# A change to a kernel

A Trainium2 kernel in Tile for eight cores. Each change is traced through the code before it is run; then its result is given, and at the end why.

## The inputs

From the reference program:

~~~python
D_MODEL = 2048
BATCH = 1
SEQ = 512
DEPTH = 1
HEAD_DIM = 128
CONV_WIDTH = D_MODEL // 2
CONV_GROUPS = CONV_WIDTH // HEAD_DIM
DIL_PAIRS = ((128, 1), (512, 4), (2048, 16))
N_DIL = len(DIL_PAIRS)
HEADS_PER_DIL = (D_MODEL // 2) // HEAD_DIM
N_PAT_HEADS = N_DIL * HEADS_PER_DIL
ATTN_OUT_WIDTH = HEADS_PER_DIL * HEAD_DIM
MIX_WIDTH = CONV_WIDTH + ATTN_OUT_WIDTH
QKV_WIDTH = N_PAT_HEADS * HEAD_DIM
PROJ_WIDTH = 3 * CONV_WIDTH + 3 * QKV_WIDTH
SPLITS = [CONV_WIDTH, 2 * CONV_WIDTH, 3 * CONV_WIDTH,
          3 * CONV_WIDTH + QKV_WIDTH, 3 * CONV_WIDTH + 2 * QKV_WIDTH]
D_FF = 256 * (-(-(8 * D_MODEL) // (3 * 256)))
N_BUCKETS = 32
MAX_DISTANCE = 2048
BLK = 128
LN_EPS = 1e-5
ALPHA = (2 * DEPTH) ** 0.25
BETA = (8 * DEPTH) ** -0.25
kernel_name = "hybrid_conv_dilated_attn_deepnorm_layer"
_drawn_inputs = setup_float32
def setup_float32(seed: int = 0) -> dict:
    key = jax.random.key(0)
    ks = jax.random.split(key, 13)
    f32 = jnp.float32
    col_scale = jnp.concatenate([
        jnp.full((CONV_WIDTH,), BETA, f32),
        jnp.ones((2 * CONV_WIDTH + 2 * QKV_WIDTH,), f32),
        jnp.full((QKV_WIDTH,), BETA, f32)])
    return {
        "x": jax.random.normal(ks[0], (BATCH, SEQ, D_MODEL), f32),
        "w_in": jax.random.normal(ks[1], (DEPTH, D_MODEL, PROJ_WIDTH), f32) * (D_MODEL ** -0.5) * col_scale,
        "conv_mix_w": jax.random.normal(ks[2], (DEPTH, 3, CONV_WIDTH), f32) * (3 ** -0.5),
        "w_out": jax.random.normal(ks[3], (DEPTH, MIX_WIDTH, D_MODEL), f32) * (MIX_WIDTH ** -0.5) * BETA,
        "ln1_g": 1.0 + 0.02 * jax.random.normal(ks[4], (DEPTH, D_MODEL), f32),
        "ln1_b": 0.02 * jax.random.normal(ks[5], (DEPTH, D_MODEL), f32),
        "w_up": jax.random.normal(ks[6], (DEPTH, D_MODEL, 2 * D_FF), f32) * (D_MODEL ** -0.5) * BETA,
        "ffn_conv_w": jax.random.normal(ks[7], (DEPTH, 3, 2 * D_FF), f32) * (3 ** -0.5),
        "ffn_conv_b": 0.02 * jax.random.normal(ks[8], (DEPTH, 2 * D_FF), f32),
        "w_down": jax.random.normal(ks[9], (DEPTH, D_FF, D_MODEL), f32) * (D_FF ** -0.5) * BETA,
        "ln2_g": 1.0 + 0.02 * jax.random.normal(ks[10], (DEPTH, D_MODEL), f32),
        "ln2_b": 0.02 * jax.random.normal(ks[11], (DEPTH, D_MODEL), f32),
        "rel_bias": 0.2 * jax.random.normal(ks[12], (N_BUCKETS, N_PAT_HEADS), f32),
    }
def setup_float32(seed=0):
    import zlib
    import numpy as np
    out = dict(_drawn_inputs(seed))
    spreads = {}
    factors = {'ln1_g': 7.775,
     'ln1_b': 7.433,
     'ffn_conv_b': 8.0,
     'ln2_g': 8.202,
     'ln2_b': 8.328,
     'rel_bias': 8.0}
    for name, (base, spread) in spreads.items():
        noise = np.random.default_rng([zlib.crc32(name.encode()), seed]).standard_normal(out[name].shape)
        drawn = base * np.exp(spread * noise) if base else spread * noise
        out[name] = __import__('jax').numpy.asarray(drawn.astype(out[name].dtype))
    for name, factor in factors.items():
        out[name] = (out[name] * factor).astype(out[name].dtype)
    return out
def setup_inputs():
    return {k: jnp.asarray(v).astype(jnp.bfloat16) for k, v in setup_float32(0).items()}
~~~

## The kernel

This version passes the check below. Lines that stand in the diff are not repeated here, as marked.

~~~python
import math
import ml_dtypes
import numpy as np
import concourse.bass as bass
from concourse import mybir
ALL = [list(range(8))]
BF = mybir.dt.bfloat16
F32 = mybir.dt.float32
ALU = mybir.AluOpType
ACT = mybir.ActivationFunctionType
AX = mybir.AxisListType
D = 2048
S = 512
HALF = 256
HD = 128
DILS = (1, 4, 16)
DFF = 5632
FC = DFF // 8
KT = D // 128
ALPHA = 2.0 ** 0.25
SCALE = HD ** -0.5
EPS = 1e-5
NEG = -1e30
def input_shard_spec():
    return {}
def _bucket(dist):
    n = np.maximum(dist, 1).astype(np.float32)
    large = 16 + (np.log(n / 16) / math.log(2048 / 16) * 16).astype(np.int32)
    large = np.minimum(large, 31)
    return np.where(dist < 16, dist, large).astype(np.int32)
def _onehot():
    m = np.zeros((33, 3, 640), np.float32)
    dist = 511 - np.arange(640)
    for g, dil in enumerate(DILS):
        ok = (dist >= 0) & (dist % dil == 0) & (dist // dil <= 128)
        b = _bucket(np.clip(dist, 0, None))
        for j in range(640):
            m[b[j] if ok[j] else 32, g, j] = 1.0
    return m.astype(ml_dtypes.bfloat16)
# ... lines 40 to 118 stand in the diff
                base = part * DFF
                nc.sync.dma_start(
                    cwr[11 * t + r0:11 * t + r0 + 5, :],
                    s_[bass.ds(pid * FC + base, 640)].rearrange("(i c) -> i c", c=128),
                )
                nc.sync.dma_start(
# ... lines 125 to 142 stand in the diff
                dst = xT[:, kk * 8:kk * 8 + 8, t * 128:(t + 1) * 128]
                if kk == 0:
# ... lines 145 to 190 stand in the diff
                nc.tensor.matmul(
# ... lines 192 to 217 stand in the diff
                spans.append((g, k0, off))
                off += 128 * (n + 1 - k0)
            W = off
            s_sb = T([128, 1280], F32, O_S, f"s_sb{n}")
            for g, k0, o in spans:
                w = 128 * (n + 1 - k0)
                ps = psum("s")
                nc.tensor.matmul(
                    ps[:, 0:w], qk[2 * g][:, n * 128:(n + 1) * 128], qk[2 * g + 1][:, k0 * 128:(n + 1) * 128],
                    start=True, stop=True,
                )
                nc.vector.tensor_tensor(s_sb[:, o:o + w], ps[:, 0:w], strips[:, g, 512 - w:512], ALU.add)
            st = sp.tile([128, 4], F32, tag="attst", bufs=2, name="attst")
            nc.vector.reduce_max(st[:, 0:1], s_sb[:, 0:W], axis=AX.X, negate=True)
            P = T([128, 1280], BF, O_S + 5120 + 2560 * (n % 2), f"P{n}")
# ... lines 233 to 248 stand in the diff
                    py[:], V[:, kb, g * 128:(g + 1) * 128], PT[:, i * 128:(i + 1) * 128],
                    start=i == 0, stop=i == len(blocks) - 1,
# ... lines 251 to 362 stand in the diff
            for tap in (1, 0):
                nc.vector.scalar_tensor_tensor(
# ... lines 365 to 400 stand in the diff
~~~

## The check

Each version is built for the chip and then run in the instruction-level simulator with its race detector on. The run must end, and the outputs must be finite and agree with the reference within bounds. A version can fail by a data race, a semaphore race, a deadlock, NaN or inf, wrong values, a read of memory that it has not written, or a refusal by the build. The simulator fills memory that was never written with NaN and refuses most reads of bytes that still belong to an earlier tile. Tile gives a tile its slot at its first write; tiles of one tag take their slots in the order in which the code first writes them, while other ready work may be reordered; a deadlock over slots is found when the kernel is built.

## Change 1, to the kernel above

~~~diff
--- before.py
+++ after.py
@@ -40,79 +40,92 @@
 def kernel(tc, ins, outs):
     nc = tc.nc
     out = outs[0]
+    x, w_in, w_up = ins["x"], ins["w_in"], ins["w_up"]
     pid = nc.sync.partition_id()
-    x = ins["x"]
-    w_in = ins["w_in"]
-    w_up = ins["w_up"]
+    ET = mybir.EngineType
+    SYNC = mybir.DependencyInfo(mybir.DependencyClass.Sync, mybir.DependencyReason.DATA)
+    def after(later, earlier):
+        tc.add_manual_dep(later.ins, earlier.ins.name, SYNC, reason="paces the weight loads")
+    bf16 = ml_dtypes.bfloat16
     onehot_d = nc.inline_tensor(_onehot(), name="onehot_c")
-    ident_d = nc.inline_tensor(np.eye(128).astype(ml_dtypes.bfloat16), name="ident_c")
-    flip_d = nc.inline_tensor(np.eye(128)[::-1].copy().astype(ml_dtypes.bfloat16), name="flip_c")
+    ident_d = nc.inline_tensor(np.eye(128).astype(bf16), name="ident_c")
+    flip_d = nc.inline_tensor(np.eye(128)[::-1].copy().astype(bf16), name="flip_c")
     p = np.arange(128)
-    blk = ((p[:, None] // 4) == (p[None, :] // 4)).astype(np.float32) / D
+    blk = ((p[:, None] // 8) == (p[None, :] // 8)).astype(np.float32) / D
     blk_d = nc.inline_tensor(blk, name="blk_c")
-    sel = np.zeros((16, 4, 128), np.float32)
+    sel = np.zeros((32, 4, 128), np.float32)
     for i in range(4):
-        for c in range(4):
-            sel[4 * i + c, i, c::4] = 1.0
-    sel_d = nc.inline_tensor(sel.astype(ml_dtypes.bfloat16), name="sel_c")
+        for c in range(8):
+            sel[8 * i + c, i, c::8] = 1.0
+    sel_d = nc.inline_tensor(sel.astype(bf16), name="sel_c")
     scr = nc.dram_tensor("bias_scr", [3, 640], BF)
+    O_WIN, O_XT, O_WUP, O_HT, O_R1, O_WOUT = 0, 49152, 65536, 110592, 126976, 143360
+    O_STRIP = O_WOUT + 8192
+    O_QK = O_STRIP + 3072
+    O_V = O_QK + 6144
+    O_CV = O_V + 3072
+    O_Y = O_CV + 5152
+    O_S = O_Y + 2048
+    O_PART = O_S + 5120 + 2 * 2560 + 2560
+    O_MISC = O_PART + 2 * 4096
+    O_FF = O_QK
+    O_UB = O_WOUT
+    MAIN = O_MISC
     with (
         tc.sbuf_pool(name="main", bufs=1) as mp,
         tc.sbuf_pool(name="small", bufs=1) as sp,
         tc.psum_pool(name="ps", bufs=1) as pp,
+        tc.manual_schedule(engines={ET.PE, ET.DVE, ET.Activation, ET.Pool, ET.SP}),
     ):
         def T(shape, dt, off, name):
             return mp.tile(shape, dt, name=name, offset=off)
         def psum(tag, shape=(128, 512), dt=F32):
             n = {"mm": 3, "s": 2, "pt": 1, "y": 1, "misc": 1}[tag]
             return pp.tile(list(shape), dt, tag=tag, bufs=n, name="ps_" + tag)
-        O_WIN, O_XT, O_WUP, O_HT, O_R1, O_WOUT = 0, 49152, 65536, 110592, 126976, 135168
-        O_STRIP, O_QK, O_V, O_CV, O_Y, O_S = 143360, 146432, 152576, 155648, 160800, 162848
-        O_PART, O_GB, O_XR, O_H1, O_Z = 175648, 179744, 183840, 185888, 187936
-        O_UB = O_WOUT
-        O_FF = 146496
-        xs = []
-        for t in range(4):
-            xt_ = T([128, D], BF, O_WUP + 4096 * t, f"xs{t}")
-            nc.sync.dma_start(xt_[:], x[0, t * 128:(t + 1) * 128, :])
-            xs.append(xt_)
-        ident = sp.tile([128, 128], BF, name="ident")
-        nc.scalar.dma_start(ident[:], ident_d[:, :])
-        flip = sp.tile([128, 128], BF, name="flip")
-        nc.scalar.dma_start(flip[:], flip_d[:, :])
         def wload(tile, base):
-            nc.sync.dma_start(
+            return nc.sync.dma_start(
                 tile,
                 w_in[0, :, bass.ds(pid * 128 + base, 128)].rearrange("(k p) c -> p k c", p=128),
             )
+        xs = [T([128, D], BF, O_WUP + 4096 * t, f"xs{t}") for t in range(4)]
         wq = [T([128, KT, 128], BF, O_WIN + 4096 * i, f"wq{i}") for i in range(6)]
         wv = T([128, 3, KT, 128], BF, O_WIN + 4096 * 6, "wv")
         wc = [T([128, KT, 128], BF, O_WIN + 4096 * (9 + i), f"wc{i}") for i in range(3)]
-        for g in range(3):
-            wload(wq[2 * g][:], 3072 + g * 1024)
-            wload(wq[2 * g + 1][:], 6144 + g * 1024)
+        ident = sp.tile([128, 128], BF, name="ident")
+        nc.scalar.dma_start(ident[:], ident_d[:, :])
+        def xload(t):
+            nc.sync.dma_start(xs[t][:], x[0, t * 128:(t + 1) * 128, :])
+        xload(0)
+        xload(1)
+        wload(wq[0][:], 3072)
+        xload(2)
+        xload(3)
         oh = T([33, 3, 640], BF, O_PART, "oh")
         nc.scalar.dma_start(oh[:], onehot_d[:, :, :])
+        flip = sp.tile([128, 128], BF, name="flip")
+        nc.scalar.dma_start(flip[:], flip_d[:, :])
+        wload(wq[1][:], 6144)
         tbl = sp.tile([33, 3], BF, name="tbl")
         nc.vector.memset(tbl[32:33, :], NEG)
         with nc.allow_non_contiguous_dma(reason="32 table entries"):
             for g in range(3):
                 nc.sync.dma_start(tbl[0:32, g:g + 1], ins["rel_bias"][:, bass.ds(pid + g * 8, 1)])
+        for g in (1, 2):
+            wload(wq[2 * g][:], 3072 + g * 1024)
+            wload(wq[2 * g + 1][:], 6144 + g * 1024)
         for g in range(3):
             wload(wv[:, g], 9216 + g * 1024)
         for i in range(3):
             wload(wc[i][:], 1024 * (0, 2, 1)[i])
-        wout = T([128, 2, D], BF, O_WOUT, "wout")
-        for i in range(2):
-            nc.sync.dma_start(wout[:, i, :], ins["w_out"][0, bass.ds(pid * 128 + 1024 * i, 128), :])
         blk_s = sp.tile([128, 128], F32, name="blk")
-        nc.scalar.dma_start(blk_s[:], blk_d[:, :])
-        sel_s = sp.tile([16, 4, 128], BF, name="sel")
-        nc.scalar.dma_start(sel_s[:], sel_d[:, :, :])
-        gbr = sp.tile([16, 512], BF, name="gbr")
+        nc.gpsimd.dma_start(blk_s[:], blk_d[:, :])
+        sel_s = sp.tile([32, 4, 128], BF, name="sel")
+        nc.gpsimd.dma_start(sel_s[:], sel_d[:, :, :])
+        gbr = sp.tile([32, 256], BF, name="gbr")
         for i, n in enumerate(("ln1_g", "ln1_b", "ln2_g", "ln2_b")):
-            nc.sync.dma_start(gbr[4 * i:4 * i + 4, :], ins[n][0, :].rearrange("(c f) -> c f", c=4))
+            nc.gpsimd.dma_start(gbr[8 * i:8 * i + 8, :], ins[n][0, :].rearrange("(c f) -> c f", c=8))
         cwr = sp.tile([47, 128], BF, name="cwr")
+        nc.sync.dma_start(cwr[44:47, :], ins["conv_mix_w"][0, :, bass.ds(pid * 128, 128)])
         srcs = [ins["ffn_conv_w"][0, t, :] for t in range(3)] + [ins["ffn_conv_b"][0, :]]
         for t, s_ in enumerate(srcs):
             for part, r0 in ((0, 0), (1, 6)):
@@ -125,18 +138,19 @@
                     cwr[11 * t + 5:11 * t + 6, 64 * part:64 * part + 64],
                     s_[bass.ds(pid * FC + base + 640, 64)].unsqueeze(0),
                 )
-        nc.sync.dma_start(cwr[44:47, :], ins["conv_mix_w"][0, :, bass.ds(pid * 128, 128)])
-        xres = [T([128, 512], BF, O_XR + 1024 * h, f"xres{h}") for h in range(2)]
-        for h in range(2):
-            for t in range(2):
-                nc.sync.dma_start(
-                    xres[h][64 * t:64 * t + 64, :],
-                    x[0, bass.ds(pid * 16 + h * HALF + t * 128, 16), :].rearrange("p (c f) -> (p c) f", c=4),
-                )
+        wout = T([128, 2, D], BF, O_WOUT, "wout")
+        for i in range(2):
+            nc.sync.dma_start(wout[:, i, :], ins["w_out"][0, bass.ds(pid * 128 + 1024 * i, 128), :])
+        xres = [sp.tile([128, 256], BF, name=f"xres{t}") for t in range(4)]
+        for t in range(4):
+            nc.sync.dma_start(
+                xres[t][:], x[0, bass.ds(pid * 16 + t * 128, 16), :].rearrange("p (c f) -> (p c) f", c=8)
+            )
         xT = T([128, KT, S], BF, O_XT, "xT")
-        for t in range(4):
+        qk = [T([128, S], BF, O_QK + 1024 * i, f"qk{i}") for i in range(6)]
+        def xpose(t):
             for kk in range(2):
-                pt = psum("mm", (128, 8, 128), BF)
+                pt = psum("s", (128, 8, 128), BF)
                 for j in range(8):
                     k = kk * 8 + j
                     nc.tensor.transpose(pt[:, j, :], xs[t][:, k * 128:(k + 1) * 128], ident[:])
@@ -145,46 +159,69 @@
                     nc.vector.tensor_copy(dst, pt[:])
                 else:
                     nc.scalar.copy(dst, pt[:])
-        bvec = sp.tile([1, 3, 640], BF, name="bvec")
+        def evict_qk(i, ps):
+            if i % 2 == 0:
+                nc.scalar.mul(qk[i][:], ps[:], SCALE)
+            else:
+                nc.vector.tensor_copy(qk[i][:], ps[:])
+        def proj_qk(i):
+            ps = psum("mm")
+            for k in range(KT):
+                nc.tensor.matmul(ps[:], wq[i][:, k, :], xT[:, k, :], start=k == 0, stop=k == KT - 1)
+            evict_qk(i, ps)
+        xpose(0)
+        xpose(1)
+        ps0 = psum("mm")
+        def proj_q0(t):
+            sl = slice(t * 128, (t + 1) * 128)
+            for k in range(KT):
+                nc.tensor.matmul(ps0[:, sl], wq[0][:, k, :], xT[:, k, sl], start=k == 0, stop=k == KT - 1)
+        proj_q0(0)
+        proj_q0(1)
+        xpose(2)
+        proj_q0(2)
+        xpose(3)
+        proj_q0(3)
+        evict_qk(0, ps0)
+        bvec = T([1, 3, 640], BF, O_PART + 3840, "bvec")
         for g in range(3):
             for hh in range(2):
-                ps = psum("misc", (1, 320))
+                ps = psum("s", (1, 320))
                 nc.tensor.matmul(ps[:], tbl[:, g:g + 1], oh[:, g, hh * 320:(hh + 1) * 320], start=True, stop=True)
                 nc.vector.tensor_copy(bvec[:, g, hh * 320:(hh + 1) * 320], ps[:])
-        nc.sync.dma_start(scr[:, :].unsqueeze(0), bvec[:])
+        nc.gpsimd.dma_start(scr[:, :].unsqueeze(0), bvec[:])
         strips = T([128, 3, 512], BF, O_STRIP, "strips")
         rows = T([128, 3, 512], BF, O_S, "rows")
-        nc.sync.dma_start(rows[:], bass.AP(scr, 0, [[1, 128], [640, 3], [1, 512]]))
+        nc.gpsimd.dma_start(rows[:], bass.AP(scr, 0, [[1, 128], [640, 3], [1, 512]]))
+        proj_qk(1)
+        proj_qk(2)
         for g in range(3):
-            ps = psum("misc")
+            ps = psum("s")
             nc.tensor.matmul(ps[:], flip[:], rows[:, g, :], start=True, stop=True)
             nc.vector.tensor_copy(strips[:, g, :], ps[:])
-        GB = T([128, 4, 512], BF, O_GB, "GB")
+        proj_qk(3)
+        GB = sp.tile([128, 4, 256], BF, name="GB")
         for i in range(4):
-            ps = psum("misc")
+            ps = psum("misc", (128, 256))
             nc.tensor.matmul(ps[:], sel_s[:, i, :], gbr[:], start=True, stop=True)
             nc.scalar.copy(GB[:, i, :], ps[:])
+        mhalf = sp.tile([128, 1], F32, name="mhalf")
+        nc.gpsimd.memset(mhalf[:], -0.5)
+        epsv = sp.tile([128, 2], F32, name="epsv")
+        nc.gpsimd.memset(epsv[:, 0:1], 0.0)
+        nc.gpsimd.memset(epsv[:, 1:2], EPS)
+        proj_qk(4)
+        proj_qk(5)
         cw = sp.tile([128, 47], F32, name="cw")
         ps = psum("misc", (128, 48), BF)
         nc.tensor.transpose(ps[:, 0:47], cwr[:], ident[0:47, 0:47])
         nc.vector.tensor_copy(cw[:], ps[:, 0:47])
-        mhalf = sp.tile([128, 1], F32, name="mhalf")
-        nc.gpsimd.memset(mhalf[:], -0.5)
-        qk = [T([128, S], BF, O_QK + 1024 * i, f"qk{i}") for i in range(6)]
         V = T([128, 4, 384], BF, O_V, "V")
         u_sb = T([128, S], BF, O_CV, "u_sb")
         tcv = T([128, S + 8], F32, O_CV + 1024, "tcv")
         ccv = T([128, S], F32, O_CV + 1024 + 2080, "ccv")
         yT = [T([128, S], BF, O_Y + 1024 * i, f"yT{i}") for i in range(2)]
-        nc.gpsimd.memset(tcv[:, 0:2], 0.0)
-        for i in range(6):
-            ps = psum("mm")
-            for k in range(KT):
-                nc.tensor.matmul(ps[:], wq[i][:, k, :], xT[:, k, :], start=k == 0, stop=k == KT - 1)
-            if i % 2 == 0:
-                nc.scalar.mul(qk[i][:], ps[:], SCALE)
-            else:
-                nc.vector.tensor_copy(qk[i][:], ps[:])
+        nc.vector.memset(tcv[:, 0:2], 0.0)
         def v_tile(t):
             ps = psum("mm")
             for k in range(KT):
@@ -192,26 +229,25 @@
                     ps[:, 0:384], xT[:, k, t * 128:(t + 1) * 128], wv[:, :, k, :], start=k == 0, stop=k == KT - 1
                 )
             nc.scalar.copy(V[:, t, :], ps[:, 0:384])
-        def conv_half(h):
+        def conv(i, h):
             lo, hi = h * HALF, (h + 1) * HALF
-            pss = []
-            for i in range(3):
-                ps = psum("mm")
-                for k in range(KT):
-                    nc.tensor.matmul(ps[:, 0:HALF], wc[i][:, k, :], xT[:, k, lo:hi], start=k == 0, stop=k == KT - 1)
-                if i == 0:
-                    nc.scalar.copy(u_sb[:, lo:hi], ps[:, 0:HALF])
-                elif i == 1:
-                    nc.vector.tensor_tensor(tcv[:, 2 + lo:2 + hi], u_sb[:, lo:hi], ps[:, 0:HALF], ALU.mult)
-                    c_ = ccv[:, lo:hi]
-                    nc.vector.tensor_scalar(c_, tcv[:, lo:hi], cw[:, 44:45], None, ALU.mult)
-                    for tap in (1, 2):
-                        nc.vector.scalar_tensor_tensor(
-                            c_, tcv[:, lo + tap:hi + tap], cw[:, 44 + tap:45 + tap], c_, ALU.mult, ALU.add
-                        )
-                else:
-                    nc.vector.tensor_tensor(yT[0][:, lo:hi], ccv[:, lo:hi], ps[:, 0:HALF], ALU.mult)
-        def attention(n):
+            ps = psum("mm")
+            for k in range(KT):
+                nc.tensor.matmul(ps[:, 0:HALF], wc[i][:, k, :], xT[:, k, lo:hi], start=k == 0, stop=k == KT - 1)
+            if i == 0:
+                nc.scalar.copy(u_sb[:, lo:hi], ps[:, 0:HALF])
+            elif i == 1:
+                nc.vector.tensor_tensor(tcv[:, 2 + lo:2 + hi], u_sb[:, lo:hi], ps[:, 0:HALF], ALU.mult)
+                c_ = ccv[:, lo:hi]
+                nc.vector.tensor_scalar(c_, tcv[:, lo:hi], cw[:, 44:45], None, ALU.mult)
+                for tap in (1, 2):
+                    nc.vector.scalar_tensor_tensor(
+                        c_, tcv[:, lo + tap:hi + tap], cw[:, 44 + tap:45 + tap], c_, ALU.mult, ALU.add
+                    )
+            else:
+                nc.vector.tensor_tensor(yT[0][:, lo:hi], ccv[:, lo:hi], ps[:, 0:HALF], ALU.mult)
+        att = {}
+        def scores(n):
             spans, off = [], 0
             for g in range(3):
                 k0 = max(0, n - 1) if g == 0 else 0
@@ -233,16 +269,21 @@
             nc.scalar.activation(P[:, 0:W], s_sb[:, 0:W], ACT.Exp, bias=st[:, 0:1], accum_out=st[:, 1:2])
             nc.vector.reciprocal(st[:, 2:3], st[:, 1:2])
             nc.vector.tensor_scalar(P[:, 0:W], P[:, 0:W], st[:, 2:3], None, ALU.mult)
+            att[n] = (P, [(g, k0 + j, o + 128 * j) for g, k0, o in spans for j in range(n + 1 - k0)])
+        def probsT(n):
+            P, blocks = att[n]
             PT = T([128, 1280], BF, O_S + 10240, f"PT{n}")
-            blocks = [(g, k0 + j, o + 128 * j) for g, k0, o in spans for j in range(n + 1 - k0)]
-            for b0 in range(0, len(blocks), 4):
-                nb = min(4, len(blocks) - b0)
-                pt = psum("pt", (128, 512), BF)
+            half = (len(blocks) + 1) // 2
+            for b0, nb, tag in ((0, half, "pt"), (half, len(blocks) - half, "misc")):
+                pt = psum(tag, (128, 1024), BF)
                 for j in range(nb):
                     o = blocks[b0 + j][2]
                     nc.tensor.transpose(pt[:, j * 128:(j + 1) * 128], P[:, o:o + 128], ident[:])
-                eng = nc.vector.tensor_copy if (b0 // 4) % 2 == 0 else nc.scalar.copy
+                eng = nc.vector.tensor_copy if b0 == 0 else nc.scalar.copy
                 eng(PT[:, b0 * 128:(b0 + nb) * 128], pt[:, 0:nb * 128])
+            att[n] = (PT, blocks)
+        def values(n):
+            PT, blocks = att[n]
             py = psum("y", (128, 128))
             for i, (g, kb, o) in enumerate(blocks):
                 nc.tensor.matmul(
@@ -251,112 +292,120 @@
                 )
             nc.scalar.copy(yT[1][:, n * 128:(n + 1) * 128], py[:])
         npart = [0]
-        def send_parts(cc, sem, recv, lhs, rhs, nk, h):
+        def send_tile(cc, sem, recv, lhs, rhs, nk, t, fine=False):
+            part = T([128, 8, 256], BF, O_PART + 4096 * (npart[0] % 2), f"part{npart[0]}")
+            npart[0] += 1
             inc = 0
-            for t in range(2):
-                tok = h * HALF + t * 128
-                for c in range(4):
-                    ps = psum("mm")
-                    for k in range(nk):
-                        nc.tensor.matmul(
-                            ps[:], lhs(k, tok), rhs(k, c), start=k == 0, stop=k == nk - 1
+            for c in range(4):
+                ps = psum("mm")
+                for k in range(nk):
+                    nc.tensor.matmul(
+                        ps[:], lhs(k)[:, t * 128:(t + 1) * 128], rhs(k, c), start=k == 0, stop=k == nk - 1
+                    )
+                dst = part[:, 2 * c:2 * c + 2, :].rearrange("p a b -> p (a b)")
+                if c % 2 == 0:
+                    nc.scalar.copy(dst, ps[:])
+                else:
+                    nc.vector.tensor_copy(dst, ps[:])
+                if fine:
+                    for e in (2 * c, 2 * c + 1):
+                        inc += cc.remote_dma_broadcast_einops(
+                            recv[e:128:8, :, :], part[:, e, :], remote_sem=sem, rearrange="R (S p) f -> S p R f"
                         )
-                    part = T([128, 512], BF, O_PART + 1024 * (npart[0] % 4), f"part{npart[0]}")
-                    npart[0] += 1
-                    if c % 2 == 0:
-                        nc.scalar.copy(part[:], ps[:])
-                    else:
-                        nc.vector.tensor_copy(part[:], ps[:])
-                    dst = recv[64 * t + c:64 * t + 64:4, :, :]
-                    inc += cc.remote_dma_broadcast_einops(
-                        dst, part[:], remote_sem=sem, rearrange="R (S p) f -> S p R f"
-                    )
+            if not fine:
+                inc = cc.remote_dma_broadcast_einops(
+                    recv[:], part[:], remote_sem=sem, rearrange="R (S p) c f -> S (p c) R f"
+                )
             cc.wait_inc(sem, inc, acquire=[recv[:]])
-        nst = [0]
-        def norm(recv, resid, gi, hname, off):
-            ps = psum("y")
-            for r in range(8):
-                nc.tensor.matmul(ps[:], ident[:], recv[:, r, :], start=r == 0, stop=r == 7)
-            z = T([128, 512], F32, O_Z, "z" + hname)
-            zz = T([128, 512], F32, O_Z + 2048, "zz" + hname)
-            st = sp.tile([128, 8], F32, tag="lnst", bufs=2, name="lnst")
-            nc.vector.scalar_tensor_tensor(z[:], resid[:], ALPHA, ps[:], ALU.mult, ALU.add, accum_out=st[:, 0:1])
-            nc.scalar.activation(zz[:], z[:], ACT.Square, accum_out=st[:, 1:2])
+        ln = {}
+        def norm_a(key, recv, resid, on_pe=False):
+            st = sp.tile([128, 8], F32, tag="lnst", bufs=4, name="lnst")
+            z = sp.tile([128, 256], F32, tag="z", bufs=4, name="z")
+            zz = sp.tile([128, 256], F32, tag="zz", bufs=2, name="zz")
+            if on_pe:
+                ps = psum("y", (128, 256))
+                for r in range(8):
+                    nc.tensor.matmul(ps[:], ident[:], recv[:, r, :], start=r == 0, stop=r == 7)
+                acc = ps[:]
+            else:
+                nc.vector.tensor_reduce(zz[:], recv[:].rearrange("p r f -> p f r"), AX.X, ALU.add)
+                acc = zz[:]
+            nc.vector.scalar_tensor_tensor(z[:], resid[:], ALPHA, acc, ALU.mult, ALU.add, accum_out=st[:, 0:1])
+            zq = sp.tile([128, 256], F32, tag="zq", bufs=2, name="zq")
+            nc.scalar.activation(zq[:], z[:], ACT.Square, accum_out=st[:, 1:2])
+            ln[key] = (z, st)
+        def norm_b(key, gi):
+            z, st = ln[key]
             pm = psum("misc", (128, 2))
             nc.tensor.matmul(pm[:], blk_s[:], st[:, 0:2], start=True, stop=True)
-            nc.vector.tensor_copy(st[:, 2:4], pm[:])
-            nc.vector.tensor_tensor(st[:, 4:5], st[:, 2:3], st[:, 2:3], ALU.mult)
-            nc.vector.scalar_tensor_tensor(st[:, 5:6], st[:, 3:4], EPS, st[:, 4:5], ALU.add, ALU.subtract)
+            nc.vector.tensor_tensor(st[:, 2:4], pm[:], epsv[:], ALU.add)
+            nc.vector.scalar_tensor_tensor(
+                st[:, 5:6], st[:, 2:3], st[:, 2:3], st[:, 3:4], ALU.mult, ALU.subtract, reverse1=True
+            )
             nc.gpsimd.tensor_tensor(st[:, 6:7], st[:, 5:6], mhalf[:], ALU.pow)
-            nc.vector.scalar_tensor_tensor(zz[:], z[:], st[:, 2:3], GB[:, gi, :], ALU.subtract, ALU.mult)
-            hh = T([128, 512], BF, off, hname)
-            nc.vector.scalar_tensor_tensor(hh[:], zz[:], st[:, 6:7], GB[:, gi + 1, :], ALU.mult, ALU.add)
-            return hh
-        h1 = []
+            nc.vector.scalar_tensor_tensor(z[:], z[:], st[:, 2:3], GB[:, gi, :], ALU.subtract, ALU.mult)
+            name = f"h{gi}_{key[1]}"
+            if gi:
+                hh = T([128, 256], BF, O_XT + 14336 + 512 * key[1], name)
+            else:
+                hh = sp.tile([128, 256], BF, name=name)
+            nc.vector.scalar_tensor_tensor(hh[:], z[:], st[:, 6:7], GB[:, gi + 1, :], ALU.mult, ALU.add)
+            ln[key] = hh
         hT = [T([128, 8, 512], BF, O_HT + 8192 * h, f"hT{h}") for h in range(2)]
-        def mix_half(h):
-            recv = T([128, 8, 512], BF, O_R1, f"recv1_{h}")
-            with tc.collective(replica_groups=ALL, shared_outs=[recv[:], hT[h][:]], sems=2) as cc:
-                send_parts(
-                    cc, cc.sems[0], recv,
-                    lambda k, tok: yT[k][:, tok:tok + 128],
-                    lambda k, c: wout[:, k, c * 512:(c + 1) * 512], 2, h,
-                )
-                hh = norm(recv, xres[h], 0, f"h1_{h}", O_H1 + 1024 * h)
-                h1.append(hh)
-                pt = psum("misc", (128, 4, 128), BF)
-                for j in range(4):
+        recv1 = [T([128, 8, 256], BF, O_R1 + 4096 * t, f"recv1_{t}") for t in range(4)]
+        def gather_h(cc, sem, h):
+            hs = sp.tile([128, 2, 8, 2, 16], BF, tag="hs", bufs=2, name="hs")
+            for t in range(2):
+                hh = ln["m", 2 * h + t]
+                pt = psum("misc", (128, 2, 128), BF)
+                for j in range(2):
                     nc.tensor.transpose(pt[:, j, :], hh[:, j * 128:(j + 1) * 128], ident[:])
-                hs = sp.tile([128, 4, 4, 32], BF, tag="hs", bufs=2, name="hs")
-                nc.vector.tensor_copy(hs[:], pt[:].rearrange("d j (tp c) -> d j c tp", c=4))
-                inc = cc.remote_dma_broadcast_einops(
-                    hT[h][:], hs[:].rearrange("d j c tp -> d (j c tp)"), remote_sem=cc.sems[1],
-                    repeat="R p f -> S p R f",
-                )
-                cc.wait_inc(cc.sems[1], inc, acquire=[hT[h][:]])
-        v_tile(0)
-        v_tile(1)
-        attention(0)
-        attention(1)
-        conv_half(0)
-        mix_half(0)
-        v_tile(2)
-        v_tile(3)
-        attention(2)
-        attention(3)
-        conv_half(1)
-        mix_half(1)
+                src = pt[:].rearrange("d j (p c) -> d j c p", c=8)
+                for j in range(2):
+                    if t == 0:
+                        nc.vector.tensor_copy(hs[:, j, :, t, :], src[:, j])
+                    else:
+                        nc.scalar.copy(hs[:, j, :, t, :], src[:, j])
+            inc = cc.remote_dma_broadcast_einops(
+                hT[h][:], hs[:].rearrange("d j c t p -> d (j c t p)"), remote_sem=sem, repeat="R p f -> S p R f"
+            )
+            cc.wait_inc(sem, inc, acquire=[hT[h][:]])
         wup = T([128, KT, 2 * FC], BF, O_WUP, "wup")
-        for (dst0, src0, n) in ((0, 0, 704), (768, DFF, 640), (704, DFF + 640, 64)):
-            for q in range(4):
-                nc.sync.dma_start(
+        wdn = T([128, 6, D], BF, O_WIN, "wdn")
+        actT = T([128, 6, S], BF, O_WIN + 24576 + 32768, "actT")
+        ub = T([128, 11, S + 2], BF, O_UB, "ub")
+        nff = [0]
+        loads = []
+        def paced(dma, gate=None):
+            if len(loads) >= 2:
+                after(dma, loads[-2])
+            if gate is not None:
+                after(dma, gate)
+            loads.append(dma)
+        def load_up(q, gate=None):
+            rows_ = slice(q * 512, (q + 1) * 512)
+            for (dst0, src0, n) in ((0, 0, 704), (768, DFF, 640), (704, DFF + 640, 64)):
+                paced(nc.sync.dma_start(
                     wup[:, 4 * q:4 * q + 4, dst0:dst0 + n],
-                    w_up[0, q * 512:(q + 1) * 512, bass.ds(pid * FC + src0, n)].rearrange("(k p) c -> p k c", p=128),
-                )
-        wdn = T([128, 6, D], BF, O_WIN, "wdn")
-        nc.gpsimd.memset(wdn[64:128, 5, :], 0.0)
-        for i in range(5):
-            nc.sync.dma_start(wdn[:, i, :], ins["w_down"][0, bass.ds(pid * FC + i * 128, 128), :])
-        nc.sync.dma_start(wdn[0:64, 5, :], ins["w_down"][0, bass.ds(pid * FC + 640, 64), :])
-        actT = T([128, 6, S], BF, O_XT, "actT")
-        nc.gpsimd.memset(actT[64:128, 5, :], 0.0)
-        ub = T([128, 11, S + 2], BF, O_UB, "ub")
-        nc.gpsimd.memset(ub[:, :, 0:2], 0.0)
-        nff = [0]
+                    w_up[0, rows_, bass.ds(pid * FC + src0, n)].rearrange("(k p) c -> p k c", p=128),
+                ), gate)
+        def load_down():
+            nc.gpsimd.memset(wdn[64:128, 5, :], 0.0)
+            for i in range(5):
+                paced(nc.sync.dma_start(wdn[:, i, :], ins["w_down"][0, bass.ds(pid * FC + i * 128, 128), :]))
+            paced(nc.sync.dma_start(wdn[0:64, 5, :], ins["w_down"][0, bass.ds(pid * FC + 640, 64), :]))
         def up_conv(i, h):
             lo, hi = h * HALF, (h + 1) * HALF
-            ps = psum("mm" if i % 2 else "s")
+            ps = psum(("mm", "s")[nff[0] % 2])
             po = ps[:, 0:HALF].rearrange("c (t r p) -> c t r p", t=2, r=8)
+            hv = hT[h][:].rearrange("d r (j c t p) -> d j c t r p", j=2, c=8, t=2)
             for kt in range(KT):
-                c, j = kt // 4, kt % 4
-                rhs = hT[h][:].rearrange("d r (j c t p) -> d j c t r p", j=4, c=4, t=2)[:, j, c]
                 nc.tensor.matmul(
-                    po, wup[:, kt, i * 128:(i + 1) * 128], rhs, start=kt == 0, stop=kt == KT - 1
+                    po, wup[:, kt, i * 128:(i + 1) * 128], hv[:, kt % 2, kt // 2], start=kt == 0, stop=kt == KT - 1
                 )
             nc.scalar.copy(ub[:, i, 2 + lo:2 + hi], ps[:, 0:HALF])
-            slot = nff[0] % 6
+            cv = T([128, HALF], F32, O_FF + 1024 * (nff[0] % 6), f"cv{nff[0]}")
             nff[0] += 1
-            cv = T([128, HALF], F32, O_FF + 1024 * slot, f"cv{nff[0]}")
             nc.vector.tensor_scalar(
                 cv[:], ub[:, i, 2 + lo:2 + hi], cw[:, 22 + i:23 + i], cw[:, 33 + i:34 + i], ALU.mult, ALU.add
             )
@@ -365,36 +414,101 @@
                     cv[:], ub[:, i, tap + lo:tap + hi], cw[:, 11 * tap + i:11 * tap + i + 1], cv[:], ALU.mult, ALU.add
                 )
             return cv
-        def ffn_half(h):
+        def up_pair(i, h):
             lo, hi = h * HALF, (h + 1) * HALF
-            for i in (5, 0, 1, 2, 3, 4):
-                ca = up_conv(i, h)
-                sg = sp.tile([128, HALF], BF, tag="sg", bufs=2, name="sg")
-                if i == 5:
-                    nc.scalar.activation(sg[0:64, :], ca[64:128, :], ACT.Silu)
-                    nc.vector.tensor_tensor(actT[0:64, 5, lo:hi], ca[0:64, :], sg[0:64, :], ALU.mult)
-                else:
-                    cg = up_conv(6 + i, h)
-                    nc.scalar.activation(sg[:], cg[:], ACT.Silu)
-                    nc.vector.tensor_tensor(actT[:, i, lo:hi], ca[:], sg[:], ALU.mult)
-            recv = T([128, 8, 512], BF, O_WIN + 24576, f"recv3_{h}")
-            fin = T([128, 8, 512], BF, O_WIN + 32768 + 8192 * h, f"fin{h}")
-            with tc.collective(replica_groups=ALL, shared_outs=[recv[:], fin[:]], sems=2) as cc:
-                send_parts(
-                    cc, cc.sems[0], recv,
-                    lambda k, tok: actT[:, k, tok:tok + 128],
-                    lambda k, c: wdn[:, k, c * 512:(c + 1) * 512], 6, h,
-                )
-                yy = norm(recv, h1[h], 2, f"y_{h}", O_FF + 8192 + 1024 * h)
-                inc = cc.remote_dma_broadcast_einops(
-                    fin[:], yy[:], remote_sem=cc.sems[1], repeat="R p f -> S p R f"
-                )
-                cc.wait_inc(cc.sems[1], inc, acquire=[fin[:]])
-            for t in range(2):
-                tok = h * HALF + t * 128
-                nc.sync.dma_start(
-                    out[0, tok:tok + 128, :].rearrange("(r p) (c f) -> (p c) r f", r=8, c=4),
-                    fin[64 * t:64 * t + 64, :, :],
-                )
-        ffn_half(0)
-        ffn_half(1)
+            ca = up_conv(i, h)
+            sg = sp.tile([128, HALF], BF, tag="sg", bufs=2, name="sg")
+            if i == 5:
+                nc.scalar.activation(sg[0:64, :], ca[64:128, :], ACT.Silu)
+                nc.vector.tensor_tensor(actT[0:64, 5, lo:hi], ca[0:64, :], sg[0:64, :], ALU.mult)
+            else:
+                cg = up_conv(6 + i, h)
+                nc.scalar.activation(sg[:], cg[:], ACT.Silu)
+                nc.vector.tensor_tensor(actT[:, i, lo:hi], ca[:], sg[:], ALU.mult)
+        def store(t, fin):
+            nc.sync.dma_start(
+                out[0, t * 128:(t + 1) * 128, :].rearrange("(r p) (c f) -> (p c) r f", r=8, c=8), fin[:]
+            )
+        mix = (lambda k: yT[k], lambda k, c: wout[:, k, c * 512:(c + 1) * 512], 2)
+        down = (lambda k: actT[:, k, :], lambda k, c: wdn[:, k, c * 512:(c + 1) * 512], 6)
+        scores(0)
+        scores(1)
+        v_tile(0)
+        v_tile(1)
+        conv(0, 0)
+        probsT(0)
+        conv(1, 0)
+        probsT(1)
+        conv(2, 0)
+        values(0)
+        values(1)
+        with tc.collective(
+            replica_groups=ALL, shared_outs=[r[:] for r in recv1] + [h[:] for h in hT], sems=6
+        ) as cc:
+            load_up(0)
+            send_tile(cc, cc.sems[0], recv1[0], *mix, 0)
+            send_tile(cc, cc.sems[1], recv1[1], *mix, 1)
+            for q in (1, 2, 3):
+                load_up(q, cc.last_trigger)
+            scores(2)
+            v_tile(2)
+            scores(3)
+            v_tile(3)
+            norm_a(("m", 0), recv1[0], xres[0])
+            conv(0, 1)
+            probsT(2)
+            norm_a(("m", 1), recv1[1], xres[1])
+            conv(1, 1)
+            norm_b(("m", 0), 0)
+            probsT(3)
+            norm_b(("m", 1), 0)
+            conv(2, 1)
+            gather_h(cc, cc.sems[4], 0)
+            values(2)
+            values(3)
+            send_tile(cc, cc.sems[2], recv1[2], *mix, 2)
+            send_tile(cc, cc.sems[3], recv1[3], *mix, 3)
+            load_down()
+            nc.gpsimd.memset(actT[64:128, 5, :], 0.0)
+            nc.vector.memset(ub[:, :, 0:2], 0.0)
+            up_pair(5, 0)
+            up_pair(0, 0)
+            norm_a(("m", 2), recv1[2], xres[2])
+            norm_a(("m", 3), recv1[3], xres[3])
+            up_pair(1, 0)
+            norm_b(("m", 2), 0)
+            norm_b(("m", 3), 0)
+            up_pair(2, 0)
+            gather_h(cc, cc.sems[5], 1)
+        recv3 = [T([128, 8, 256], BF, O_WIN + 24576 + 4096 * t, f"recv3_{t}") for t in range(4)]
+        fin = [T([128, 8, 256], BF, O_WIN + 40960 + 4096 * t, f"fin{t}") for t in range(4)]
+        def finish(cc, t):
+            norm_b(("f", t), 2)
+            inc = cc.remote_dma_broadcast_einops(
+                fin[t][:], ln["f", t][:], remote_sem=cc.sems[4 + t], repeat="R p f -> S p R f"
+            )
+            cc.wait_inc(cc.sems[4 + t], inc, acquire=[fin[t][:]])
+            store(t, fin[t])
+        with tc.collective(
+            replica_groups=ALL, shared_outs=[r[:] for r in recv3] + [f[:] for f in fin], sems=8
+        ) as cc:
+            up_pair(3, 0)
+            up_pair(4, 0)
+            send_tile(cc, cc.sems[0], recv3[0], *down, 0)
+            send_tile(cc, cc.sems[1], recv3[1], *down, 1)
+            up_pair(5, 1)
+            up_pair(0, 1)
+            norm_a(("f", 0), recv3[0], ln["m", 0])
+            norm_a(("f", 1), recv3[1], ln["m", 1])
+            up_pair(1, 1)
+            finish(cc, 0)
+            finish(cc, 1)
+            up_pair(2, 1)
+            up_pair(3, 1)
+            up_pair(4, 1)
+            send_tile(cc, cc.sems[2], recv3[2], *down, 2)
+            send_tile(cc, cc.sems[3], recv3[3], *down, 3, fine=True)
+            norm_a(("f", 2), recv3[2], ln["m", 2])
+            finish(cc, 2)
+            norm_a(("f", 3), recv3[3], ln["m", 3], on_pe=True)
+            finish(cc, 3)
~~~

### Trace

1. The diff in order.
- Constants: `blk` groups by 8 partitions, `sel` becomes [32, 4, 128], and the offsets move: `O_WOUT` 143360, `O_STRIP` through `O_PART` as sums, `O_FF = O_QK`, `O_UB = O_WOUT`.
- Context: `tc.manual_schedule` covers five engines.
- Loads: reordered; some go to `nc.gpsimd`; `gbr` is [32, 256], and four `xres` tiles sit in the small pool.
- Transposes and projections: `xpose` uses tag "s", and `proj_q0` fills one bank in four column groups.
- Bias: `bvec` moves to `O_PART + 3840`; strips use tag "s".
- Attention: split into `scores`, `probsT`, `values`; tags "pt" and "misc".
- Exchange: `send_tile` per 128 tokens, 4096-byte parts; `norm_a`/`norm_b`; `gather_h`.
- FFN: `paced` loads, `up_pair`, `actT` at 57344, `recv3` at 24576, `fin` at 40960, and two collectives with 6 and 8 semaphores.

2. Offsets in numbers. `O_STRIP` = 143360 + 8192 = 151552. `O_QK` = 154624, `O_V` = 160768, `O_CV` = 163840, `O_Y` = 168992, `O_S` = 171040. `O_PART` = 171040 + 5120 + 5120 + 2560 = 183840, and two parts of 8·256·2 = 4096 end at 192032.

3. Does the small pool fit above 192032? In bytes: ident 256, flip 256, tbl 6, blk 512, sel 1024, gbr 512, cwr 256, xres 2048, GB 2048, mhalf 4, epsv 8, cw 188. Then attst 32, lnst 128, z 4096, zz 2048, zq 2048, four first-norm outputs 2048, hs 2·1024 = 2048, sg 1024. The sum is 20590, and the total is 212622. The Trainium skill's SBUF page gives about 208 KiB usable after the DMA scratch, 212992 bytes. Rounding the smallest tiles to 32 bytes adds about 114, which still fits.

4. PSUM: are there enough banks? Tags give 3 + 2 + 1 + 1 + 1 = 8. `psum(tag, (128, 1024), BF)` is 2048 bytes, one bank. For n = 3 there are 2 + 4 + 4 = 10 blocks and `half` is 5, so 640 columns are used. For n = 0 there are 3 blocks, split 2 and 1. Both fit.

5. Does `proj_q0` lose partial sums by opening four groups in one bank? Each t runs all 16 k before the next t starts. A later start flag clears written-bits, not data, as the Trainium skill's PSUM page states, and no earlier group adds again. The values survive to `evict_qk(0, ps0)`.

6. Layout of the norm. `"p (c f) -> (p c) f", c=8` gives partition 8p + c; `blk` averages 8 partitions over D; `sel[8 * i + c, i, c::8]` picks row c of vector i for those partitions. Variance: `epsv` adds (0, EPS), then mean·mean and `reverse1=True` give E + eps − mean². This agrees with the removed code.

7. `gather_h` writes (j, c, t, p); `up_conv` views "d r (j c t p)" with j=2, c=8, t=2, and kt indexes kt % 2, kt // 2. Channel = c·256 + j·128 = 128·kt. The eight receive rows and 2·8·2·16 = 512 columns match `hT`.

8. Reused weight space. `xs` occupies 65536..81920 inside `wup` (65536..110592); the transposes that read `xs` are written before `load_up(0)`. `wdn` 0..24576 overlays `wq`, whose readers precede. `actT` is 57344..63488 inside `xT`, whose last reader is `conv(2, 1)`, before the memset. The final norm outputs take 63488..65536, clear of `actT`. `fin` is 40960..57344 and touches only finished `wc` and `xT`. All these go from older tiles to newer ones in code order.

9. `bvec` at `O_PART + 3840` begins where `oh` ends (3·640·2 = 3840) and ends at 191520. Later parts overlay both after their readers. Nothing is crossed here.

10. The FFN buffers: does `ub` stay clear of the `cv` ring? `ub = T([128, 11, S + 2], BF, O_UB, "ub")` is 11·514·2 = 11308 bytes, from 143360 to 154668. `cv` starts at `O_FF + 1024 * (nff[0] % 6)` with `O_FF` = 154624. So slot 0 spans 154624..155648 and shares 44 bytes with `ub`. Those are the last 22 elements of `ub[:, 10, :]`, columns 492 to 513.

11. Was the same overlap there before? The removed values are `O_WOUT` = 135168 and `O_FF` = 146496; `ub` ended at 146476, 20 bytes below. The new `O_FF = O_QK` counts only 8192 + 3072 = 11264 bytes above `O_UB`, 44 too few. The overlap is new.

12. Are the two alive together? `nc.vector.memset(ub[:, :, 0:2], 0.0)` is the first write of `ub` and takes its range. Then `up_pair(5, 0)` calls `up_conv(5, 0)` with `nff[0]` = 0, which writes `ub[:, 5, 2:258]` and then writes `cv0` by `nc.vector.tensor_scalar`, its first write. `cv0` needs bytes that `ub` holds.

13. When is `ub` released? After all its accessors. The very same `tensor_scalar` reads `ub[:, i, 2 + lo:2 + hi]`; the following taps read it again, and later calls use it until `up_pair(4, 1)` in the second collective. `cv0` can therefore take its space only after instructions that include its own first writer and readers. A reordering cannot help: the writer of `cv0` is itself an accessor of `ub`.

14. Could the overlap instead pass silently and spoil values? Slot 0 recurs at `nff` = 6, 12 and 18, and tile 10 with h = 1 really writes columns 258..513. But the kernel relies everywhere on Tile holding a later tile until an overlapping earlier one is released, as with `part` and `PT`, so the cycle over space is met at build.

15. Remaining places. `paced` waits on `loads[-2]`, an earlier DMA, and the gate `cc.last_trigger` belongs to sends already written, so those edges point backwards. `norm_a(..., on_pe=True)` uses tag "y" once `values(3)` is finished. The collective's internals are not printed.

16. Weighing: steps 3 to 9 and 15 hold no fault. The 44-byte overlap of steps 10 to 13 is certain on every schedule and precedes any simulated run. The forecast is a space cycle found when the kernel is built, `cv0` waiting for `ub` while `ub` waits for the instruction that writes `cv0`; wrong values or a refused read are the less likely forms.

Verdict before the run: it deadlocks (chance of passing: 5 in 100).

### Result

The version deadlocked.

~~~text
concourse.bass_interp.DeadlockException: Deadlock detected!
Tile ps_misc_867 (needed by I-868, InstMatmult from kernel.py::340) is waiting for a slot of tag 'misc' of pool 'ps' (bufs=1); all of that tag's slots are held by ps_misc_860.
Tile PT3_852 (needed by I-866, InstTensorCopy from kernel.py::283) is waiting for a slot of tag 'offset=181280 bytes=2560 bufs=1 align_bytes=32' of pool 'main' (bufs=1); all of that tag's slots are held by PT2_803.
If the tiles on a line above must be live at the same time, raise bufs= for their tag or give some of them another tag.
If tiles on the same bytes must be live at the same time, give one of them other bytes, for example with offset= or a larger ring window.
Core 0, ins I-869, InstTensorTensor from kernel.py::341 deadlocked waiting for instruction I-868, InstMatmult from kernel.py::340 to complete in instruction I-869
Core 0, ins I-869, InstTensorTensor from kernel.py::341 deadlocked waiting for instruction I-859, InstTensorCopy from kernel.py::283 to start in instruction I-869
Core 0, ins I-870, InstTensorScalarPtr from kernel.py::342 deadlocked waiting for instruction I-869, InstTensorTensor from kernel.py::341 to complete in instruction I-870
Core 0, ins I-871, InstTensorTensor from kernel.py::345 deadlocked waiting for instruction I-870, InstTensorScalarPtr from kernel.py::342 to complete in instruction I-871
Core 0, ins I-872, InstTensorScalarPtr from kernel.py::346 deadlocked waiting for instruction I-869, InstTensorTensor from kernel.py::341 to complete in instruction I-872
Core 0, ins I-872, InstTensorScalarPtr from kernel.py::346 deadlocked waiting for instruction I-870, InstTensorScalarPtr from kernel.py::342 to start in instruction I-872
Core 0, ins I-874, InstTensorScalarPtr from kernel.py::352 deadlocked waiting for instruction I-871, InstTensorTensor from kernel.py::345 to complete in instruction I-874
[cut]
~~~

## Trying a fix

`I-868`, the `norm_b` matmul, needs the one "misc" bank, held by `ps_misc_860`, the second half of `probsT(3)`. `I-866` must empty it into `PT3`, at 171040 + 10240 = 181280, where `PT2` still lies. The readers of `PT2` are in `values(2)`, written after `norm_b(("m", 1), 0)`; under `tc.manual_schedule` PE stops at `I-868` and never reaches them. DVE's `I-869` follows its held first-half copy `I-859`. The message is cut. The change wrote both `probsT` calls before `values` yet kept one `PT` place. Consecutive `PT` need separate bytes. Odd ones can use `O_S`: `s_sb` of the same n is finished, the next is written after `values`. No call moves, and `PT1` is mended too. Separately, steps 10 to 13 found the 44 bytes shared by `ub` and `cv0`; `O_FF` must clear them.

~~~diff
--- before.py
+++ after.py
@@ -69,5 +69,5 @@
     O_PART = O_S + 5120 + 2 * 2560 + 2560
     O_MISC = O_PART + 2 * 4096
-    O_FF = O_QK
+    O_FF = O_QK + 64
     O_UB = O_WOUT
     MAIN = O_MISC
@@ -273,5 +273,5 @@
         def probsT(n):
             P, blocks = att[n]
-            PT = T([128, 1280], BF, O_S + 10240, f"PT{n}")
+            PT = T([128, 1280], BF, O_S + 10240 * (1 - n % 2), f"PT{n}")
             half = (len(blocks) + 1) // 2
             for b0, nb, tag in ((0, half, "pt"), (half, len(blocks) - half, "misc")):
~~~

`PT3` takes 171040 to 173600 once `s_sb3` is used up, so `I-866` frees "misc" and PE goes on to `values(2)`. `s_sb2` waits only for `values(1)`, written earlier. `cv` now spans 154688 to 160832, past the end of `ub` at 154668; its last 64 bytes cross `V`, whose readers in `values(3)` precede. No pool grows. The remaining risk is a fault in the two collectives that no run has reached, such as a race or an ordering hold. Chance of passing: 77 in 100.

The patched version passed the check.

The run confirms that the two lines together pass; neither was tested alone, and the patched version was not run on a chip. The patch cures the fault for the check and keeps every call in place. `s_sb2` now waits for `values(1)`, already written before it. "Consecutive `PT` need separate bytes" is too strong: `values(2)` written before `probsT(3)` would also free `PT2` in time. "`PT1` is mended too" names no fault seen: between `probsT(1)` and `values(0)` only `conv(2, 0)` is written.

## Why change 1 failed

The deciding rules are that a slot is held until its readers finish and that each engine listed in `tc.manual_schedule` keeps written order. The message shows both held slots and the order on DVE, where `I-869` waits for `I-859` to start. That the readers of `PT2` stand behind `I-868` on PE is read from the printed code, since the message is cut. `"misc": 1` gives the single bank. Before the change, `attention(n)` wrote the copies into its PT and the matmuls reading it together, so each PT was read before the next was wanted.

On a chip. The build stops while the instructions are being ordered, so no program exists and nothing reaches a chip.

The trace in hindsight. The verdict, a deadlock, was right. It was reached by a wrong cause: step 16 forecasts that `cv0` and `ub` close the cycle, while the message names other tiles.

Step 16: "steps 3 to 9 and 15 hold no fault" is false. Step 4 counted eight banks, one of them for "misc", and the widths, but did not follow who holds that one slot. Step 14 mentions `PT` and never follows its order.

The 44 bytes are real arithmetic: `ub` ends at 154668 and `O_FF` was 154624. The patched version starts `cv` at 154688, so it is free of that. Whether the overlap alone would stop the build was not run; the result does not settle it.

To carry over. When a change splits a routine into stages and interleaves them under a fixed engine order, check for each one-slot tile that its last reader is written before the next tile's first writer or, where it is written after, that neither it nor anything between them on the reader's engine waits, directly or through other instructions and slots, for that writer or for anything behind it on its own engine.
